# A change to a kernel

A Trainium2 kernel in raw Bass. Each change is traced through the code before it is run; then its result is given, and at the end why.

## The inputs

From the reference program:

~~~python
D_MODEL = 1024
BATCH = 1
SEQ = 256
DEPTH = 2
GRID_W = 64
CTX_LEN = 256
N_EVEN = (DEPTH + 1) // 2
N_ODD = DEPTH // 2
MLSTM_HEADS = 4
MLSTM_DQK = 64
MLSTM_DV = 128
MLSTM_CHUNK = 64
HGRN_HEADS = 4
HGRN_DK = 128
HGRN_DV = 128
HGRN_CHUNK = 32
HYENA_WIDTH = 512
HYENA_GROUPS = 8
HYENA_ORDER = 2
HYENA_EMB = 33
HYENA_FILTER_HIDDEN = 64
HYENA_SHORT = 3
HYENA_TARGET = 1e-2
HYENA_FAST_PCT = 0.3
HYENA_SLOW_PCT = 1.5
RET_HEADS = 4
RET_DQK = 128
RET_DV = 128
RET_CHUNK = 64
ROPE_BASE = 10000.0
N_EXPERTS = 64
TOP_K = 8
EXPERT_HIDDEN = 256
SHARED_HIDDEN = 256
ROUTED_SCALE = 2.5
MOE_BLOCK = 128
DEEPNORM_ALPHA = (2 * DEPTH) ** 0.25
DEEPNORM_BETA = (8 * DEPTH) ** -0.25
EPS = 1e-5
NEG_BIG = -1e30
MLSTM_SPLITS = (MLSTM_HEADS * MLSTM_DQK, MLSTM_HEADS * MLSTM_DQK, MLSTM_HEADS * MLSTM_DV, MLSTM_HEADS * MLSTM_DV, 4 * MLSTM_HEADS)
HGRN_SPLITS = (HGRN_HEADS * HGRN_DK, HGRN_HEADS * HGRN_DV, HGRN_HEADS * HGRN_DK, HGRN_HEADS * HGRN_DK, HGRN_HEADS * HGRN_DV)
~~~

The reference program's inputs, by name, type and shape:

~~~text
x: float32 [1, 256, 1024]
c: float32 [1, 1024]
ctx: float32 [1, 256, 1024]
c_ctx: float32 [1024]
ada_w: float32 [2, 1024, 6144]
ada_b: float32 [2, 6144]
ln_w: float32 [2, 2, 1024]
ln_b: float32 [2, 2, 1024]
even_w_in: float32 [1, 1024, 4112]
mlstm_gate_b: float32 [1, 4, 4]
mlstm_norm_w: float32 [1, 512]
hgrn_lb: float32 [1, 512]
hgrn_norm_w: float32 [1, 512]
even_w_out: float32 [1, 1024, 1024]
odd_w_in: float32 [1, 1024, 3584]
hy_conv_w: float32 [1, 3, 1536]
hy_conv_b: float32 [1, 1536]
hy_f_w1: float32 [1, 33, 64]
hy_f_b1: float32 [1, 64]
hy_f_w2: float32 [1, 64, 64]
hy_f_b2: float32 [1, 64]
hy_f_w3: float32 [1, 64, 64]
hy_f_b3: float32 [1, 64]
hy_f_freq: float32 [1, 64]
hy_f_wout: float32 [1, 64, 2048]
hy_skip: float32 [1, 2, 512]
hy_norm_w: float32 [1, 512]
ret_log_decay: float32 [1, 2, 4]
ret_norm_w: float32 [1, 512]
odd_w_out: float32 [1, 1024, 1024]
router_w: float32 [2, 1024, 64]
router_bias: float32 [2, 64]
exp_w1: float32 [2, 64, 1024, 256]
exp_w3: float32 [2, 64, 1024, 256]
exp_w2: float32 [2, 64, 256, 1024]
sh_w1: float32 [2, 1024, 256]
sh_w3: float32 [2, 1024, 256]
sh_w2: float32 [2, 256, 1024]
~~~

## The kernel

This version passes the check below. Parts that the changes do not touch are left out, as marked.

~~~python
import itertools
import math
from contextlib import ExitStack
from dataclasses import dataclass
import numpy as np
import concourse.bass as bass
from concourse import mybir
P = 128
D = 1024
KT = D // P
T = 512
NT = T // P
CTX = 256
LAT = 256
TW = 512
HEADS = 4
# ... lines 17 to 20 left out
TOPK = 8
# ... lines 22 to 28 left out
DEPTH = 4
# ... lines 30 to 37 left out
HYW = 512
# ... lines 39 to 52 left out
def shape_tables():
    i = np.arange(P)
    ident = np.eye(P, dtype=np.float32)
# ... lines 56 to 60 left out
    slots, half = np.arange(P)[:, None], SB // 2
# ... lines 62 to 111 left out
def new_sem(g, name):
    g.n_sems += 1
    sem = g.nc.alloc_semaphore(f"{name}_{g.n_sems}")
    g.sems.append(sem)
    return sem
# ... lines 117 to 156 left out
class Prefetch:
    def __init__(self, g, take, ctx, name, shape, source):
        self.tile = take(ctx, shape)
        self.loaded, self.source = new_sem(g, f"{name}_loaded"), source
    def start(self, eng):
        eng.dma_start(self.tile[:], self.source).then_inc(self.loaded, 16)
class AdaRows:
    PER_GROUP = 4
    def __init__(self, g, work, slots, bank, rows):
        self.g, self.slots, self.bank, self.rows = g, slots, bank, rows
        self.work = work
        self.pieces = [(i, l, group, part) for i, (l, group) in enumerate(work) for part in range(self.PER_GROUP)]
        self.loaded = [new_sem(g, "ada_w_loaded") for _ in slots]
        self.used, self.copied, self.turned, self.added = (new_sem(g, x) for x in ("ada_w_used", "ada_rows_copied", "ada_turned", "ada_added"))
# ... lines 171 to 183 left out
        bank = self.g.bank[self.bank]
# ... lines 185 to 192 left out
    def copy(self, act, i):
        act.wait_ge(self.used, self.PER_GROUP * (i + 1))
        if i >= len(self.rows):
            act.wait_ge(self.turned, i - len(self.rows) + 1)
        for j in range(4):
            self.g.nc.scalar.activation(self.rows[i % len(self.rows)][32 * j:32 * j + 2], self.g.bank[self.bank][32 * j:32 * j + 2, :],
                                        ACT.Copy).then_inc(self.copied, 1)
    def turn(self, pe, i):
# ... lines 201 to 203 left out
        last.then_inc(self.turned, 1)
    def add(self, dve, i):
        nc, (l, group) = self.g.nc, self.work[i]
        part = slice(group * 16, group * 16 + 16)
        dve.wait_ge(self.turned, i + 1)
        src = self.g.bank[self.bank][:].rearrange("p (c j x) -> p j c x", c=4, x=32)[:, :, :, 0:2]
        nc.vector.tensor_tensor(self.g.mods[:, l, part].rearrange("p (j c) v -> p j c v", j=4), src,
                                self.g.ada_bias[:, l, part].rearrange("p (j c) -> p j c", j=4).unsqueeze(3).broadcast_to([P, 4, 4, 2]), ALU.add).then_inc(self.added, 1)
        dve.wait_ge(self.added, 2 * i + 1)
        scale = {0: 1, 1: 3, 2: 4}[group]
# ... lines 214 to 216 left out
def start_stage(g):
    nc = g.nc
    c_loaded, table_loaded, bias_loaded, h_loaded, act_done, zeroed = (new_sem(g, x) for x in (
        "c_loaded", "tables_loaded", "ada_b_loaded", "h_loaded", "silu_done", "zero_row_ready"))
    with ExitStack() as ctx:
        ring = g.arena.bottom(ctx, [P, 4, 2 * 2048])
        ada = AdaRows(g, [(0, 0)], [ring[:, i] for i in range(4)], 0, [g.ada_rows[:, 0]])
        with nc.Block() as block:
            @block.sync
            def _(sp):
                sp.dma_start(g.c_cols[:], g.dram["c_cols"]).then_inc(c_loaded, 16)
                ada.load(sp)
                sp.dma_start(g.base[:], g.dram["t_base"]).then_inc(table_loaded, 16)
                sp.dma_start(g.ada_bias[:], g.dram["ada_b"].rearrange("l p c -> p l c")).then_inc(bias_loaded, 16)
                sp.dma_start(g.h[:], g.dram["x_all"]).then_inc(h_loaded, 16)
                sp.wait_ge(h_loaded, 16)
            @block.gpsimd
            def _(pool):
                pool.memset(g.zero_row[:], 0.0).then_inc(zeroed, 1)
                pool.memset(g.ada_rows[:], 0.0).then_inc(zeroed, 1)
                pool.wait_ge(zeroed, 2)
            @block.scalar
            def _(act):
                act.wait_ge(c_loaded, 16)
                nc.scalar.activation(g.c_act[:], g.c_cols[:], ACT.Silu).then_inc(act_done, 1)
                act.wait_ge(zeroed, 2)
                ada.copy(act, 0)
            @block.tensor
            def _(pe):
                pe.wait_ge(act_done, 1)
                for n in range(len(ada.pieces)):
                    ada.multiply(pe, n)
                pe.wait_ge(table_loaded, 16)
                ada.turn(pe, 0)
            @block.vector
# ... lines 252 to 264 stand in the diff
        last = g.nc.tensor.matmul(bank[:, j * P:(j + 1) * P], col, g.ident, start=True, stop=True)
# ... lines 266 to 276 stand in the diff
        def _(sp):
            prefetch.start(sp)
# ... lines 279 to 308 stand in the diff
        self.ring = g.arena.bottom(ctx, [P, self.SLOTS, KT, 512])
        self.loaded = [new_sem(g, "w_in_loaded") for _ in range(self.SLOTS)]
        self.next = 0
    def load(self, eng):
        slot = self.next % self.SLOTS
        eng.dma_start(self.ring[:, slot], self.weights[self.groups[self.next]]).then_inc(self.loaded[slot], 16)
        self.next += 1
    def start(self, eng):
        for _ in self.groups[:self.SLOTS]:
            self.load(eng)
def projection_stage(g, weights, jobs, side=None, prefetched=None):
    nc = g.nc
    produced, squashed, act_evac, dve_evac = (new_sem(g, x) for x in ("proj_produced", "proj_sigmoid", "proj_act_evac", "proj_dve_evac"))
    outs = []
    for gi, (_, kind, tiles, dst, fn) in enumerate(jobs):
        for j in (range(4) if kind == "T" else range(len(tiles))):
# ... lines 325 to 332 left out
    with ExitStack() as ctx:
        w_in = prefetched or InputWeights(g, ctx, weights, [w for w, *_ in jobs])
# ... lines 335 to 341 left out
        with nc.Block() as block:
            @block.sync
            def _(sp):
                for gi in range(w_in.next, len(jobs)):
                    if gi >= SLOTS:
                        sp.wait_ge(produced, last_of[gi - SLOTS] + 1)
                    w_in.load(sp)
                if side:
                    side.sync(sp)
            if side:
                @block.gpsimd
                def _(pool):
                    side.load(pool)
            @block.tensor
            def _(pe):
                for n in range(slots):
# ... lines 358 to 361 left out
                    gi, kind, tiles, j, dst, fn = outs[n]
# ... lines 363 to 382 left out
            def _(act):
                for n in range(slots):
# ... lines 385 to 388 left out
                    gi, kind, tiles, j, dst, fn = outs[n]
                    wd = (tiles[-1] + 1 - tiles[0]) * P if kind == "T" else 512
# ... lines 391 to 401 left out
            def _(dve):
                for n in range(slots):
# ... lines 404 to 407 left out
                    gi, kind, tiles, j, dst, fn = outs[n]
                    wd = (tiles[-1] + 1 - tiles[0]) * P if kind == "T" else 512
# ... lines 410 to 432 left out
class EvenSide:
# ... lines 434 to 439 left out
    def __init__(self, g, ctx, s, room, ring):
# ... lines 441 to 446 left out
        self.loaded, self.made, self.activated, self.step, self.turned, self.act_step, self.moved = (new_sem(g, x) for x in (
# ... lines 448 to 453 left out
        self.side_loaded, self.scored, self.rows_made, self.clamped, self.exped, self.weighted, self.read, self.summed = (new_sem(g, x) for x in (
            "mlstm_w_loaded", "scores_ready", "max_rows_ready", "clamped", "exp_ready", "weights_ready", "values_used", "values_summed"))
        self.mstep, self.var_ready, self.rooted, self.normed, self.mix_turned, self.mix_copied = (new_sem(g, x) for x in (
# ... lines 457 to 460 left out
        self.through = lambda h, d: self.first(h, d) + per[d]
        half = {(d, jj): sum(1 for j, *_ in self.pieces[d] if j // 2 == jj) for d in range(2) for jj in range(2)}
        order = [(0, 0), (1, 0), (0, 1), (1, 1)]
        self.weighed = lambda h, d, jj: h * sum(per) + sum(half[x] for x in order[:order.index((d, jj)) + 1])
        self.link = self.mlink = self.plink = None
# ... lines 466 to 648 left out
        link = self.link = self.link or Chain(dve, self.step)
# ... lines 650 to 701 left out
        link = self.plink = self.plink or Chain(dve, self.pstep)
# ... lines 703 to 776 left out
        link, tri = self.mlink, self.g.lower if d else self.g.upper
# ... lines 778 to 787 left out
        nc, link, g = self.g.nc, self.mlink, self.g
# ... lines 789 to 791 left out
        for half in range(2):
# ... lines 793 to 809 left out
        nc, link, st, y = self.g.nc, self.mlink, self.st, self.y[:]
# ... lines 811 to 817 left out
        nc, link, st, y = self.g.nc, self.mlink, self.st, self.y[:]
# ... lines 819 to 825 left out
def norm_stage(g, y, tiles, groups, center, gate, w_name, mix_base, tag, prefetch=None, rows=()):
    nc = g.nc
    nt = len(tiles)
    width = 512 // groups
    loaded, step, rooted, turned, copied, row_ready, row_copied = (new_sem(g, x) for x in (
        "norm_w_loaded", "norm_step", "norm_root", "mix_turned", "mix_copied", "row_ready", "row_copied"))
    with ExitStack() as ctx:
# ... lines 833 to 836 left out
        with nc.Block() as block:
            @block.sync
            def _(sp):
                sp.dma_start(w[:], g.dram[w_name]).then_inc(loaded, 16)
                if prefetch:
                    prefetch.start(sp)
# ... lines 843 to 862 left out
            def _(act):
                def keep_rows(some):
                    for n in some:
                        act.wait_ge(row_ready, n + 1)
                        nc.scalar.activation(rows[n][-1], g.bank[4 + n % 4][:], ACT.Copy).then_inc(row_copied, 1)
                keep_rows(range(min(4, len(rows))))
                act.wait_ge(step, marks["var"])
                nc.scalar.activation(st[:, 1], st[:, 1], ACT.Sqrt).then_inc(rooted, 1)
                keep_rows(range(4, len(rows)))
                for c in range(4):
                    act.wait_ge(turned, c + 1)
                    nc.scalar.activation(g.mix[:, mix_base + c, tiles[0] * P:(tiles[-1] + 1) * P],
                                         g.bank[c][:, 0:nt * P], ACT.Copy).then_inc(copied, 1)
            @block.tensor
            def _(pe):
                for n, (layer, which, v, half, _) in enumerate(rows):
                    if n >= 4:
                        pe.wait_ge(row_copied, n - 3)
                    mod_row_half(g, layer, which, v, half, g.bank[4 + n % 4]).then_inc(row_ready, 1)
                pe.wait_ge(step, marks["gated"])
                for c in range(4):
                    for n in range(nt):
                        last = nc.tensor.transpose(g.bank[c][:, n * P:(n + 1) * P], y[:, n, c * P:(c + 1) * P], g.ident)
                    last.then_inc(turned, 1)
def hgrn_stage(g, s, prefetch):
# ... lines 888 to 892 left out
    (zeroed, turned, k1_ready, scored, masked, located, stated, state_zeroed, out_ready, added) = (new_sem(g, x) for x in (
        "sc_zeroed", "k1_turned", "k1_ready", "hgrn_scored", "hgrn_masked", "s_loc_ready", "state_ready", "state_zeroed",
        "hgrn_out_ready", "hgrn_added"))
    with ExitStack() as ctx:
# ... lines 897 to 903 left out
        with nc.Block() as block:
            @block.gpsimd
            def _(pool):
                pool.memset(sc, 0.0).then_inc(zeroed, 1)
                pool.wait_ge(zeroed, 1)
            @block.sync
            def _(sp):
                prefetch.start(sp)
            @block.tensor
            def _(pe):
                def turn_keys(n):
# ... lines 915 to 921 left out
                    last.then_inc(turned, 1)
# ... lines 923 to 958 left out
            def _(act):
                for n in range(len(seq)):
                    act.wait_ge(turned, n + 1)
                    if n >= 2:
                        act.wait_ge(located, HEADS * TILE_CH * (n - 1))
                    nc.scalar.activation(k1t[n % 2], g.bank[0][:].rearrange("p (h t) -> p h t", h=HEADS), ACT.Copy).then_inc(k1_ready, 1)
# ... lines 965 to 1001 left out
class Norm:
    y: object
    groups: int
    center: bool
    gate: object
    w_name: str
    rows: list
def tail_stage(g, l, tiles, norm, w_out, z, ln, vt, shift, scale):
    nc = g.nc
    nt = len(tiles)
    streams = range(2) if tiles[0] == 0 else range(1)
    v_rows = g.v_dram[l].rearrange("(n p) d -> n p d", p=P)
    (ln_loaded, router_loaded, produced, used, step, rooted, shifted, stored, turned, copied, scored, squashed, row_made, row_copied) = (
        new_sem(g, x) for x in ("ln_loaded", "router_loaded", "y_produced", "y_used", "ln_step", "ln_root", "v_ready", "v_stored", "v_turned",
                                "v_copied", "router_scored", "router_sigmoid", "row_made", "row_copied"))
    gate_rows = row_halves(l, 5, streams, g.mod_row)
# ... lines 1018 to 1024 stand in the diff
        stats, mv, rw = sb("ln_stats", [P, 2, 2, 6]), sb("ln_mv", [P, 4, 4]), sb("router_w", [P, KT, EXPERTS])
        sq, st, nw = (g.arena.bottom(ctx, shape) for shape in ([P, nt, 512], [P, 2, nt, groups], [P, 512]))
        marks = {}
        w = w_out.tile
        with nc.Block() as block:
            @block.sync
            def _(sp):
                sp.dma_start(nw, g.dram[norm.w_name]).then_inc(norm_loaded, 16)
                sp.dma_start(rw[:], g.dram["router_w"][l]).then_inc(router_loaded, 16)
                sp.wait_ge(mix_turned, nt)
                sp.dma_start(ln, g.dram["ln_rows"][l, 0]).then_inc(ln_loaded, 16)
                load_experts(g, sp, l, 0, LOADED_IN_TAIL[l])
                for n in range(nt):
                    sp.wait_ge(shifted, n + 1)
                    sp.dma_start(v_rows[n], vt[:, n]).then_inc(stored, 16)
                sp.wait_ge(stored, 16 * nt)
            @block.vector
            def _(dve):
                link = Chain(dve, step)
                if norm.center:
                    link(nc.vector.tensor_reduce(st[:, 0], flat, AX.X, ALU.add))
                    link(nc.vector.tensor_scalar(st[:, 0], st[:, 0], 1.0 / width, None, ALU.mult))
                    link(nc.vector.tensor_tensor(flat, flat, st[:, 0].unsqueeze(3).broadcast_to([P, nt, groups, width]), ALU.subtract))
                link(nc.vector.tensor_tensor(sq[:], y, y, ALU.mult))
                link(nc.vector.tensor_reduce(st[:, 1], sq.rearrange("p i (n w) -> p i n w", w=width), AX.X, ALU.add))
                link(nc.vector.tensor_scalar(st[:, 1], st[:, 1], 1.0 / width, EPS, ALU.mult, ALU.add))
                marks["norm"] = link.n
                dve.wait_ge(norm_rooted, 1)
                link(nc.vector.reciprocal(st[:, 1], st[:, 1]))
                for n in range(nt):
                    link(nc.vector.tensor_tensor(flat[:, n], flat[:, n], st[:, 1, n].unsqueeze(2).broadcast_to([P, groups, width]), ALU.mult))
                    if n == 0:
                        dve.wait_ge(norm_loaded, 16)
# ... lines 1058 to 1064 stand in the diff
                    for half in range(2):
                        cols = slice(half * 512, (half + 1) * 512)
                        dve.wait_ge(produced, 2 * n + half + 1)
                        nc.vector.tensor_tensor(zz[:, cols], g.bank[(2 * n + half) % 4][:], g.mod_row[:, v, cols], ALU.mult).then_inc(used, 1)
                    dve.wait_ge(used, 2 * n + 2)
                    link(nc.vector.scalar_tensor_tensor(zz, g.h[:, i], ALPHA, zz, ALU.mult, ALU.add))
                    for half in range(2):
                        link(nc.vector.bn_stats(stats[:, n % 2, half], zz[:, half * 512:(half + 1) * 512]))
# ... lines 1073 to 1077 left out
                    link(nc.vector.tensor_scalar(zz, zz, mv[:, n, 0:1], mv[:, n, 2:3], ALU.subtract, ALU.mult))
                    if n == 0:
# ... lines 1080 to 1085 stand in the diff
            def _(pe):
                def output(n, half):
                    u, i = 2 * n + half, tiles[n]
# ... lines 1089 to 1102 left out
                def turn(n):
                    pe.wait_ge(shifted, n + 1)
                    for half in range(2):
                        if n:
                            pe.wait_ge(copied, 2 * (n - 1) + half + 1)
                        for j in range(4):
                            k = 4 * half + j
                            last = nc.tensor.transpose(g.bank[4 + half][:, j * P:(j + 1) * P], vt[:, n, k * P:(k + 1) * P], g.ident)
                        last.then_inc(turned, 1)
                def score(n):
                    i = tiles[n]
                    pe.wait_ge(copied, 2 * n + 2)
# ... lines 1115 to 1132 stand in the diff
                    if n + 1 < nt:
                        output(n + 1, 0)
# ... lines 1135 to 1141 left out
                for n, (layer, which, v, half, _) in enumerate(gate_rows):
                    mod_row_half(g, layer, which, v, half, g.bank[n]).then_inc(row_made, 1)
            @block.scalar
            def _(act):
# ... lines 1146 to 1160 stand in the diff
                    for half in range(2):
                        act.wait_ge(turned, 2 * n + half + 1)
                        nc.scalar.activation(g.xt[:, 4 * half:4 * half + 4, i * P:(i + 1) * P],
                                             g.bank[4 + half][:].rearrange("p (k t) -> p k t", k=4), ACT.Copy).then_inc(copied, 1)
                    act.wait_ge(scored, n + 1)
                    nc.scalar.activation(g.sig[:, n], g.bank[6 + n % 2][:, 0:EXPERTS], ACT.Sigmoid).then_inc(squashed, 1)
# ... lines 1167 to 1173 stand in the diff
        "ln_loaded", "ln_step", "ln_root", "ln_normed", "diag_made", "y_rows_used", "y_rows_added"))
    BY_PE = 5
    BY_DVE = TOPK - BY_PE
    PAIRS = TOPK // 2
    RING = 13
    fetched = [new_sem(g, f"y_fetched{s}") for s in range(RING)]
    rows = y_dram.rearrange("(n p j k) d -> n j p k d", p=P, j=PAIRS, k=2)
# ... lines 1181 to 1184 left out
    sh_down, sh_down_loaded = rest[:, 0:2 * D], new_sem(g, "sh_down_loaded")
    ln, z = (rest[:, (2 + 2 * i) * D:(4 + 2 * i) * D].rearrange("p (a d) -> p a d", a=2) for i in range(2))
    with ExitStack() as ctx:
# ... lines 1188 to 1193 stand in the diff
        with nc.Block() as block:
            @block.sync
            def _(sp):
                load_expert(sp, sh_down, g.dram["experts"][l * (EXPERTS + 1), W13 // PIECE:]).then_inc(sh_down_loaded, 16)
                for u in range(nt * PAIRS):
                    if u >= RING:
                        n, j = (u - RING) // PAIRS, (u - RING) % PAIRS
                        by_pe = min(2 * j + 2, BY_PE)
                        sp.wait_ge(rows_used, n * BY_PE + by_pe)
                        if 2 * j + 2 > BY_PE:
                            sp.wait_ge(rows_added, n * BY_DVE + 2 * j + 2 - BY_PE)
# ... lines 1205 to 1210 stand in the diff
                for n in range(nt):
                    for m in range(2):
                        for half in range(2):
                            nc.tensor.matmul(g.bank[2 * n + half][:], r["sh_hidden"][m][:, n * P:(n + 1) * P],
                                             sh_down[:, m * D + half * 512:m * D + (half + 1) * 512], start=m == 0, stop=False)
                    for k in range(BY_PE):
                        at, count = piece(n, k)
                        pe.wait_ge(fetched[at], count)
                        pe.wait_ge(diag_made, n * BY_PE + k + 1)
                        for half in range(2):
                            last = nc.tensor.matmul(g.bank[2 * n + half][:], diag[:, n * BY_PE + k], ring[:, at, k % 2, half * 512:(half + 1) * 512],
                                                    start=False, stop=k == BY_PE - 1)
                        last.then_inc(rows_used, 1)
            @block.vector
            def _(dve):
                link = Chain(dve, step)
                def gather_up(n):
                    i, zz = tiles[n], z[:, n % 2]
                    v = 1 if i < 2 else 0
                    for k in range(BY_PE, TOPK):
# ... lines 1231 to 1233 left out
                        if k == BY_PE:
                            nc.vector.tensor_scalar(zz, row, gate, None, ALU.mult).then_inc(rows_added, 1)
                        else:
                            nc.vector.scalar_tensor_tensor(zz, row, gate, zz, ALU.mult, ALU.add).then_inc(rows_added, 1)
# ... lines 1238 to 1249 left out
                def scale(n):
# ... lines 1251 to 1253 left out
                    marks["scale", n] = link.n
                def finish(n):
                    zz = z[:, n % 2]
                    dve.wait_ge(normed, n + 1)
# ... lines 1258 to 1264 stand in the diff
                        finish(n - 1)
                    scale(n)
                finish(nt - 1)
            @block.scalar
            def _(act):
                for n in range(nt):
                    for k in range(BY_PE):
                        nc.scalar.activation(diag[:, n * BY_PE + k], g.ident, ACT.Copy, scale=r["gate"][:, n, k:k + 1]).then_inc(diag_made, 1)
                for n in range(nt):
                    act.wait_ge(step, marks["var", n])
                    nc.scalar.activation(mv[:, n, 3:4], mv[:, n, 2:3], ACT.Sqrt).then_inc(rooted, 1)
                    act.wait_ge(step, marks["scale", n])
                    nc.scalar.activation(z[:, n % 2], z[:, n % 2], ACT.Identity, bias=mv[:, n, 3:4], scale=mv[:, n, 2:3]).then_inc(normed, 1)
# ... lines 1278 to 1286 left out
def routing_stage(g, l, tiles, r):
    nc = g.nc
    nt = len(tiles)
    NB = r["max_blocks"]
    (loaded, step, ranked, marked, indexed, listed, laid, weighed) = (new_sem(g, x) for x in (
        "router_loaded", "router_step", "ranks_ready", "slots_marked",
        "slots_indexed", "slot_list_copied", "slots_laid_out", "scores_picked"))
    sh_loaded, sh_up_ready, sh_silu_ready = (new_sem(g, x) for x in ("shared_loaded", "sh_up_ready", "sh_silu_ready"))
# ... lines 1295 to 1324 left out
            def _(sp):
                sp.dma_start(rb, g.dram["router_b"][l]).then_inc(loaded, 16)
                load_expert(sp, shared[:, 0:W13], experts[0, 0:W13 // PIECE]).then_inc(sh_loaded, 16)
                load_experts(g, sp, l, LOADED_IN_TAIL[l], LOADED_IN_ROUTING[l])
# ... lines 1329 to 1421 left out
            def _(act):
                act.wait_ge(sh_up_ready, 1)
                nc.scalar.activation(silu, g.bank[0][:, 0:n_tok], ACT.Silu).then_inc(sh_silu_ready, 1)
                act.wait_ge(indexed, nt)
                nc.scalar.activation(listing, g.bank[4][0:SB, 0:NB], ACT.Copy).then_inc(listed, 1)
            @block.gpsimd
            def _(pool):
                for n in range(nt):
                    pool.wait_ge(step, marks["slot", n])
                    pool.tensor_tensor(in_slot[:, n % 2], in_slot[:, n % 2], val[:, n].unsqueeze(2).broadcast_to([P, TOPK, SB]), ALU.mult).then_inc(marked, 1)
                for n in range(nt):
                    pool.wait_ge(step, marks["picked"])
                    pool.tensor_tensor(onehot[:, n], onehot[:, n], sig[:, n].unsqueeze(1).broadcast_to([P, TOPK, EXPERTS]), ALU.mult).then_inc(weighed, 1)
def blocks_stage(g, l, n_tok, r, v_dram, y_dram):
# ... lines 1436 to 1438 left out
    gathered, stored = ([new_sem(g, f"{x}{q}") for q in range(DEPTH)] for x in ("gathered", "stored"))
# ... lines 1440 to 1446 left out
    with ExitStack() as ctx:
# ... lines 1448 to 1459 left out
        with nc.Block() as block:
            @block.sync
            def _(sp):
                def load(turn, s):
                    e = turn * SLOTS + s
                    end = sp.value_load(r["ends"][0:1, bass.ds(e - SLOTS, 1)], min_val=0, max_val=r["max_blocks"])
                    sp.wait_ge(y_done, end)
                    sp.sem_inc(loads_sent, 1)
                    load_expert(sp, w[:, s], experts[e]).then_inc(loaded[s], 16)
                load_experts(g, sp, l, LOADED_IN_ROUTING[l], SLOTS - 1)
                sp.wait_ge(sh_up_done, 1)
                load_experts(g, sp, l, SLOTS - 1, SLOTS)
                with sp.Fori(1, WHOLE_TURNS) as turn:
                    for s in range(SLOTS):
                        load(turn, s)
                for s in range(LAST_EXPERTS):
                    load(WHOLE_TURNS, s)
            @block.gpsimd
            def _(pool):
# ... lines 1479 to 1486 left out
                def list_scatter(b, p, q, again=True):
                    if again:
                        pool.wait_ge(stored[q], 16 * p)
                        pool.sem_inc(stores_sent, 1)
                    pool.tensor_copy(sidx[q][:], r["scatter"][:, bass.ds(b, 1)]).then_inc(scatter_listed, 1)
                def scatter(b, q):
# ... lines 1493 to 1495 left out
                    pool.indirect_dma_start(y_halves, bass.IndirectOffsetOnAxis(ap=sidx[q][:], axis=0), y[:, q], None,
                                            bounds_check=2 * TOPK * n_tok - 1, oob_is_err=False).then_inc(stored[q], 16)
                def turned(b):
# ... lines 1499 to 1530 left out
                for q in range(DEPTH):
                    pool.wait_ge(stored[q], 16 * turns)
                    pool.sem_inc(all_stored, 1)
            @block.tensor
            def _(pe):
                def turn_hidden(b):
                    pe.wait_ge(hidden_done, b + 1)
                    nc.tensor.transpose(g.bank[2][:, 0:P], hidden, g.ident).then_inc(hid_turned, 1)
# ... lines 1539 to 1585 left out
            def _(act):
                def squash(b):
                    act.wait_ge(up_done, b + 1)
                    act.wait_ge(hidden_done, b)
                    nc.scalar.activation(silu, g.bank[1][:, 0:P], ACT.Silu).then_inc(silu_done, 1)
                act.wait_ge(sh_up_done, 1)
                nc.scalar.activation(sh_silu, g.bank[SHARED_BANK][:, 0:n_tok], ACT.Silu).then_inc(sh_silu_done, 1)
                turns = all_turns(act)
                act.wait_ge(up_done, 1)
                nc.scalar.activation(silu, g.bank[1][:, 0:P], ACT.Silu).then_inc(silu_done, 1)
                for q in range(1, DEPTH):
                    squash(q)
                with act.Fori(1, turns) as p:
                    for q in range(DEPTH):
                        squash(DEPTH * p + q)
            @block.vector
            def _(dve):
# ... lines 1603 to 1613 left out
                def copy_y(b, p, q, again=True):
                    dve.wait_ge(y_done, b + 1)
                    if again:
                        dve.wait_ge(stored[q], 16 * p)
# ... lines 1618 to 1642 left out
                        turn(p, q)
                for q in range(DEPTH):
# ... lines 1645 to 1651 stand in the diff
    max_blocks = most_blocks(n_tok)
    v_dram, y_dram = g.v_dram[l], g.y_dram[0:TOPK * n_tok]
    with ExitStack() as ctx:
        sb = lambda n, shape, dt=F32: ctx.enter_context(nc.sbuf_tensor(f"moe_{n}{l}", shape, dt))
        r = {"max_blocks": max_blocks, "gate": sb("gate", [P, nt, TOPK]), "gather": sb("gather", [P, max_blocks, 2], U32)[:],
             "scatter": sb("scatter", [P, max_blocks], U32)[:], "sh_hidden": (sb("sh_hidden", [P, n_tok])[:], g.xt[:].rearrange("p k t -> p (k t)")[:, KT * T - n_tok:]),
             "turns": sb("turns", [1, 1], mybir.dt.int32), "befores": sb("befores", [1, EXPERTS], mybir.dt.int32), "lasts": sb("lasts", [1, EXPERTS], mybir.dt.int32),
             "ends": sb("ends", [1, EXPERTS], mybir.dt.int32), "w": g.w,
# ... lines 1660 to 1666 stand in the diff
    with ExitStack() as ctx:
        g.mix = g.arena.top(ctx, [P, KT, T])
# ... lines 1669 to 1673 left out
        with ExitStack() as c3:
# ... lines 1675 to 1683 left out
            s["prep"] = [{"k": late[:, 1, 0], "K1": flat(ff), "D1": late[:, 1, 1], "Q1": flat(qkT), "Q2": flat(e[:, 0]), "dend": dend[:, 0]},
                         {"k": flat(g.mod_row), "K1": flat(fb), "D1": flat(e[:, 1]), "Q1": v1.rearrange("p i h c -> p (i h c)")[:, 0:2048], "Q2": flat(o),
                          "dend": dend[:, 1]}]
            ones = new_sem(g, "v_ones")
            with ExitStack() as c4:
                with nc.Block() as block:
                    @block.gpsimd
                    def _(pool):
# ... lines 1692 to 1698 stand in the diff
                projection_stage(g, g.dram["even_w_in"], [
                    (0, "T", allt, lambda j: (qT if j < 2 else kT)[:, j % 2], "q_scale"),
                    (1, "N", allt, lambda j: v1[:, j, :, 0:P], "heads"),
                    (2, "N", allt, lambda j: o[:, j], "sigmoid"),
                    (3, "T", allt, lambda j: q[:, j], "silu"),
                    (5, "T", allt, lambda j: ff[:, j], "sigmoid"),
                    (6, "T", allt, lambda j: fb[:, j], "sigmoid"),
                    (4, "N", allt, lambda j: v[:, j], "copy"),
                    (7, "N", allt, lambda j: hg[:, j], "silu")],
                    lambda ctx: EvenSide(g, ctx, s, room, [late[:, i].rearrange("p a c -> p (a c)") for i in range(2)]), prefetched=w_in)
# ... lines 1709 to 1711 left out
        shift, scale, z = (x.rearrange("p (v d) -> p v d", v=2) for x in (late[:, 1, 1], flat(v), flat(q)))
        norm = Norm(y, HEADS, False, hg, "hgrn_norm_w",
# ... lines 1714 to 1717 left out
class HyenaShifts:
    def __init__(self, g, ctx, u):
        self.g, self.u = g, u
        self.rows = g.nc.dram_tensor("hy_padded", (3, LAT + 2, HYW), F32, kind="Internal").ap()
        last = g.arena.bottom(ctx, [P, 2 * HYW])
# ... lines 1723 to 1727 left out
        self.cleared = new_sem(g, "hy_ends_cleared")
        self.kept = [new_sem(g, "hy_stream_kept") for _ in range(3)]
        self.shifted = [new_sem(g, "hy_shifted") for _ in range(3)]
    def clear_ends(self, eng):
        for row in (0, LAT + 1):
            eng.dma_start(self.rows[:, row], self.g.zero_row[:]).then_inc(self.cleared, 16)
    def move(self, eng, turn, stream):
        rows = self.rows[stream]
        eng.dma_start(rows[1:LAT + 1].rearrange("(i p) c -> p i c", p=P), self.u[:, :, stream]).then_inc(self.kept[stream], 16)
        if turn == 0:
            eng.wait_ge(self.cleared, 32)
        eng.wait_ge(self.kept[stream], 16)
        eng.dma_start(self.prev[stream], rows[0:LAT].rearrange("(i p) c -> p i c", p=P)).then_inc(self.shifted[stream], 16)
        eng.dma_start(self.nxt[stream], rows[2:LAT + 2].rearrange("(i p) c -> p i c", p=P)).then_inc(self.shifted[stream], 16)
class HyenaFilters:
# ... lines 1743 to 1751 left out
    def __init__(self, g, ctx, filt, then, shifts):
# ... lines 1753 to 1758 left out
        self.loaded, self.made, self.stepped, self.sines, self.decayed = (new_sem(g, x) for x in (
# ... lines 1760 to 1762 left out
        self.link = None
# ... lines 1764 to 1769 left out
        for prefetch in self.then:
# ... lines 1771 to 1806 left out
        link = self.link = self.link or Chain(dve, self.stepped)
# ... lines 1808 to 1829 left out
def hyena_stage(g, u, filt, tables, shifts):
    nc = g.nc
    step = new_sem(g, "hy_step")
    uspec, kspec, kcopied, pointed, inv = (new_sem(g, x) for x in (
        "u_spectrum", "k_spectrum", "k_copied", "spec_ready", "conv_ready"))
    with ExitStack() as ctx:
        sb = lambda n, shape: g.arena.bottom(ctx, shape)
        prev, nxt, shifted = shifts.prev, shifts.nxt, shifts.shifted
# ... lines 1838 to 1845 left out
        with nc.Block() as block:
            @block.vector
            def _(dve):
                link = Chain(dve, step)
                def convolve(stream):
                    part = slice(stream * HYW, (stream + 1) * HYW)
                    dve.wait_ge(shifted[stream], 32)
# ... lines 1853 to 1912 left out
            def _(act):
                for order in range(2):
                    for c in range(2):
                        for f in range(2):
                            act.wait_ge(kspec, 4 * order + 2 * c + f + 1)
                            nc.scalar.activation(ker[:, order, c, f], g.bank[4 * order + 2 * c + f][:], ACT.Copy).then_inc(kcopied, 1)
class RetentionSide:
    BANKS, TAIL = 8, 0
    def __init__(self, g, work, decays, q, k):
# ... lines 1922 to 1927 left out
        self.rope_loaded = new_sem(g, "rope_loaded")
# ... lines 1929 to 1931 left out
        self.loaded, self.exped, self.stepped = (new_sem(g, x) for x in ("ret_loaded", "ret_exp", "ret_step"))
        self.link = None
# ... lines 1934 to 1946 left out
    def act(self, act, h):
# ... lines 1948 to 1953 left out
        for d, dst in enumerate((self.decays[:, h], self.back[:, h % 2])):
            self.g.nc.scalar.activation(dst, self.delta[:, d], ACT.Exp, scale=self.lg[:, d, h:h + 1]).then_inc(self.exped, 1)
    def rotate(self, dve, src, i, output):
        nc, link = self.g.nc, self.link
# ... lines 1958 to 1975 left out
        nc, link = self.g.nc, self.link or Chain(dve, self.stepped)
        self.link = link
# ... lines 1978 to 1984 left out
def retention_stage(g, q, k, v, y, e, prefetch):
    nc = g.nc
    turned, copied, scored, weighted, summed, ycopied = (new_sem(g, x) for x in (
        "qk_turned", "qk_copied", "ret_scored", "ret_weighted", "ret_summed", "ret_copied"))
    with ExitStack() as ctx:
        sb = lambda n, shape: g.arena.bottom(ctx, shape)
        qT, kT = sb("qT", [P, HEADS, LAT]), sb("kT", [P, HEADS, T])
        with nc.Block() as block:
            @block.sync
            def _(sp):
                prefetch.start(sp)
# ... lines 1996 to 2008 left out
            def _(pe):
                for h in range(HEADS):
# ... lines 2011 to 2015 left out
                    last.then_inc(turned, 1)
# ... lines 2017 to 2019 left out
                    last.then_inc(turned, 1)
# ... lines 2021 to 2031 left out
            def _(act):
                for h in range(HEADS):
                    act.wait_ge(turned, 2 * h + 1)
                    nc.scalar.activation(qT[:, h], g.bank[2 * (h % 2)][:, 0:LAT], ACT.Copy, scale=float(P) ** -0.5).then_inc(copied, 1)
                    act.wait_ge(turned, 2 * h + 2)
                    nc.scalar.activation(kT[:, h], g.bank[2 * (h % 2) + 1][:], ACT.Copy).then_inc(copied, 1)
            @block.vector
            def _(dve):
                for h in range(HEADS):
                    for j in range(NT):
                        dve.wait_ge(scored, h * NT + j // 2 * 2 + 2)
                        nc.vector.tensor_tensor(e[:, h, j], e[:, h, j], g.bank[2 * (h % 2) + j // 2][:, (j % 2) * LAT:(j % 2 + 1) * LAT], ALU.mult).then_inc(weighted, 1)
                    if h >= 1:
                        finish(dve, h - 1)
                finish(dve, HEADS - 1)
def odd_layer(g):
    nc = g.nc
    allt, lat = list(range(NT)), [2, 3]
    with ExitStack() as ctx:
        g.mix = g.arena.top(ctx, [P, KT, T])
        with ExitStack() as c2:
            sb = lambda n, shape: g.arena.bottom(c2, shape)
            u, filt = sb("hy_u", [P, 2, 3, HYW]), sb("hy_filt", [P, 2, 2, 2, HYW])
            tables = {name: Prefetch(g, g.arena.bottom, c2, f"hy_{name}", shape, g.dram[source]) for name, shape, source in (
                ("conv", [P, 4, 3 * HYW], "hy_conv"), ("dft", [P, 8 * LAT], "t_dft"), ("skip", [P, 2, HYW], "hy_skip"))}
# ... lines 2057 to 2063 stand in the diff
            hyena_stage(g, u[:], filt, tables, shifts)
            norm_stage(g, u[:, :, 2], lat, HYW // GROUP, False, None, "hy_norm_w", 0, "y")
        w_out = Prefetch(g, g.arena.top, ctx, "w_out1", [P, KT, D], g.dram["odd_w_out"])
        pair = g.arena.top(ctx, [P, 2, 2, 512])
        rg, y = pair[:, 0], pair[:, 1]
        with ExitStack() as c2:
# ... lines 2070 to 2072 left out
            projection_stage(g, g.dram["odd_w_in"], [
                (3, "N", lat, lambda j: q[:, j], "copy"),
                (4, "N", allt, lambda j: k[:, j], "copy"),
                (5, "N", allt, lambda j: v[:, j], "copy"),
# ... lines 2077 to 2083 stand in the diff
    g.nc, g.dram, g.n_sems, g.sems = nc, dram, 0, []
    with ExitStack() as ctx:
        sb = lambda n, shape: ctx.enter_context(nc.sbuf_tensor(n, shape, F32))
        g.h = sb("h", [P, NT, D])
        g.xt = sb("xt", [P, KT, T])
# ... lines 2089 to 2091 left out
        g.mods = sb("mods", [P, 2, MODS * KT, 2])
        g.mod_row = sb("mod_row", [P, 2, D])
        g.ident, g.upper, g.lower = (g.base[:, i * P:(i + 1) * P] for i in range(3))
# ... lines 2095 to 2101 left out
        g.bank = [ctx.enter_context(nc.psum_tensor(f"bank{i}", [P, 512], F32)) for i in range(8)]
        g.y_dram = nc.dram_tensor("y_rows", (T * TOPK, D), F32, kind="Internal").ap()
        g.v_dram = [nc.dram_tensor(f"v_tokens{l}", (n, D), F32, kind="Internal").ap() for l, n in enumerate((T, LAT))]
# ... lines 2105 to 2113 left out
        recycle_sems(g)
        moe(g, 0, list(range(NT)))
# ... lines 2116 to 2128 stand in the diff
    i = {k: np.asarray(v) for k, v in i.items()}
    L = 2
# ... lines 2131 to 2136 left out
    ln = np.stack([i["ln_w"], i["ln_b"]], 2)
    a["ln_rows"] = np.broadcast_to(ln[:, :, None], (L, 2, P, 2, D))
    we = i["even_w_in"][0]
    groups, gates = np.concatenate([we[:, :1536], we[:, 1552:]], 1), we[:, 1536:1552]
# ... lines 2141 to 2179 left out
~~~

## The check

Each version is built for the chip and then run in the instruction-level simulator with its race detector on. The run must end, and the outputs must be finite and agree with the reference within bounds. A version can fail by a data race, a semaphore race, a deadlock, NaN or inf, wrong values, a read of memory that it has not written, or a refusal by the build. The simulator fills memory that was never written with NaN and refuses most reads of bytes that still belong to an earlier tile.

## Change 1, to the kernel above

~~~diff
--- before.py
+++ after.py
@@ -252,13 +252,6 @@
             def _(dve):
                 dve.wait_ge(bias_loaded, 16)
                 ada.add(dve, 0)
-def mod_rows(g, l, which):
-    for v in range(2):
-        for k in range(KT):
-            col = g.mods[:, l, which * KT + k, v:v + 1].broadcast_to([P, P])
-            last = g.nc.tensor.matmul(g.bank[4 + 2 * v + k // 4][:, (k % 4) * P:(k % 4 + 1) * P], col, g.ident,
-                                      start=True, stop=True)
-    return last
 def mod_row_half(g, l, which, v, half, bank):
     for j in range(4):
         col = g.mods[:, l, which * KT + 4 * half + j, v:v + 1].broadcast_to([P, P])
@@ -266,11 +259,9 @@
     return last
 def row_halves(l, which, streams, tile):
     return [(l, which, v, half, tile[:, v, half * 512:(half + 1) * 512]) for v in streams for half in range(2)]
-def modulate_stage(g, l, shift, scale, tiles, rows, prefetch):
+def modulate_stage(g, l, shift, scale, prefetch):
     nc = g.nc
-    t0, n = tiles[0] * P, len(tiles) * P
-    streams = [(1, 0, CTX), (0, CTX, T)] if tiles[0] == 0 else [(0, CTX, T)]
-    turned, modulated, row_ready, row_copied = (new_sem(g, x) for x in ("turned", "modulated", "row_ready", "row_copied"))
+    turned, modulated, shifted = (new_sem(g, x) for x in ("turned", "ctx_modulated", "latents_modulated"))
     mods = g.mods[:, l]
     with nc.Block() as block:
         @block.sync
@@ -279,30 +270,24 @@
         @block.tensor
         def _(pe):
             for k in range(KT):
-                if k >= 4:
-                    pe.wait_ge(modulated, len(streams) * (k - 3))
-                for i in tiles:
-                    last = nc.tensor.transpose(g.bank[k % 4][:, i * P:(i + 1) * P], g.h[:, i, k * P:(k + 1) * P], g.ident)
+                if k >= 8:
+                    pe.wait_ge(modulated, k - 7)
+                    pe.wait_ge(shifted, k - 7)
+                for i in range(NT):
+                    last = nc.tensor.transpose(g.bank[k % 8][:, i * P:(i + 1) * P], g.h[:, i, k * P:(k + 1) * P], g.ident)
                 last.then_inc(turned, 1)
-            if rows is not None:
-                mod_rows(g, l, rows).then_inc(row_ready, 1)
         @block.scalar
         def _(act):
             for k in range(KT):
                 act.wait_ge(turned, k + 1)
-                for v, a, b in streams:
-                    nc.scalar.activation(g.xt[:, k, a:b], g.bank[k % 4][:, a:b], ACT.Identity,
-                                         bias=mods[:, shift * KT + k, v:v + 1],
-                                         scale=mods[:, scale * KT + k, v:v + 1]).then_inc(modulated, 1)
+                nc.scalar.activation(g.xt[:, k, 0:CTX], g.bank[k % 8][:, 0:CTX], ACT.Identity,
+                                     bias=mods[:, shift * KT + k, 1:2], scale=mods[:, scale * KT + k, 1:2]).then_inc(modulated, 1)
         @block.vector
         def _(dve):
-            if rows is None:
-                return
-            dve.wait_ge(row_ready, 1)
-            for v in range(2):
-                for half in range(2):
-                    nc.vector.tensor_copy(g.mod_row[:, v, half * 512:(half + 1) * 512],
-                                          g.bank[4 + 2 * v + half][:]).then_inc(row_copied, 1)
+            for k in range(KT):
+                dve.wait_ge(turned, k + 1)
+                nc.vector.tensor_scalar(g.xt[:, k, CTX:T], g.bank[k % 8][:, CTX:T], mods[:, scale * KT + k, 0:1],
+                                        mods[:, shift * KT + k, 0:1], ALU.mult, ALU.add).then_inc(shifted, 1)
 class InputWeights:
     def __init__(self, g, ctx, weights, groups, slots=3):
         self.weights, self.groups, self.SLOTS = weights, groups, slots
@@ -1018,7 +1003,7 @@
     norm_loaded, norm_rooted, mix_turned, mix_copied, mod_ready, mod_copied = (new_sem(g, x) for x in (
         "norm_w_loaded", "norm_root", "mix_turned", "mix_copied", "mod_row_ready", "mod_row_copied"))
     y, groups, rows = norm.y, norm.groups, norm.rows
-    width = 512 // groups
+    width, early = 512 // groups, 2 * len(streams)
     flat = y.rearrange("p i (n w) -> p i n w", w=width)
     with ExitStack() as ctx:
         sb = lambda n, shape: ctx.enter_context(nc.sbuf_tensor(f"{n}{l}", shape, F32))
@@ -1058,7 +1043,7 @@
                     link(nc.vector.tensor_tensor(y[:, n], y[:, n], nw, ALU.mult))
                     link(nc.vector.tensor_tensor(y[:, n], y[:, n], norm.gate[:, n], ALU.mult))
                     marks["mixed", n] = link.n
-                dve.wait_ge(mod_copied, len(rows))
+                dve.wait_ge(mod_copied, early)
                 for n, i in enumerate(tiles):
                     v = 1 if i < 2 else 0
                     zz = z[:, n % 2]
@@ -1080,6 +1065,8 @@
                         dve.wait_ge(ln_loaded, 16)
                     link(nc.vector.tensor_tensor(zz, zz, ln[:, 0], ALU.mult))
                     link(nc.vector.tensor_tensor(g.h[:, i], zz, ln[:, 1], ALU.add))
+                    if n == 0:
+                        dve.wait_ge(mod_copied, len(rows))
                     link(nc.vector.tensor_tensor(vt[:, n], g.h[:, i], scale[:, v], ALU.mult))
                     nc.vector.tensor_tensor(vt[:, n], vt[:, n], shift[:, v], ALU.add).then_inc(shifted, 1)
             @block.tensor
@@ -1115,18 +1102,28 @@
                     for k in range(KT):
                         last = nc.tensor.matmul(g.bank[6 + n % 2][:, 0:EXPERTS], g.xt[:, k, i * P:(i + 1) * P], rw[:, k], start=k == 0, stop=k == KT - 1)
                     last.then_inc(scored, 1)
-                for n, (layer, which, v, half, _) in enumerate(rows):
-                    if n >= 4:
-                        pe.wait_ge(mod_copied, n - 3)
-                    mod_row_half(g, layer, which, v, half, g.bank[4 + n % 4]).then_inc(mod_ready, 1)
-                pe.wait_ge(mod_copied, len(rows))
+                def make_row(n):
+                    layer, which, v, half, _ = rows[n]
+                    if n >= early:
+                        pe.wait_ge(mod_copied, max(early, n - 1))
+                    mod_row_half(g, layer, which, v, half, g.bank[4 + (n if n < early else n % 2)]).then_inc(mod_ready, 1)
+                for n in range(early):
+                    make_row(n)
                 for n in range(2):
+                    if n == 0:
+                        pe.wait_ge(mod_copied, early)
                     turn_mix(n)
                 pe.wait_ge(w_out.loaded, 16)
                 output(0, 0)
                 for n in range(2, nt):
                     turn_mix(n)
+                half_way = (early + len(rows)) // 2
+                for n in range(early, half_way):
+                    make_row(n)
                 output(0, 1)
+                for n in range(half_way, len(rows)):
+                    make_row(n)
+                pe.wait_ge(mod_copied, len(rows))
                 pe.wait_ge(mix_copied, nt)
                 pe.wait_ge(router_loaded, 16)
                 for n in range(nt):
@@ -1146,15 +1143,14 @@
                 def keep_rows(some):
                     for n in some:
                         act.wait_ge(mod_ready, n + 1)
-                        nc.scalar.activation(rows[n][-1], g.bank[4 + n % 4][:], ACT.Copy).then_inc(mod_copied, 1)
-                early = len(rows) * 2 // 3
+                        nc.scalar.activation(rows[n][-1], g.bank[4 + (n if n < early else n % 2)][:], ACT.Copy).then_inc(mod_copied, 1)
                 keep_rows(range(early))
                 act.wait_ge(step, marks["norm"])
                 nc.scalar.activation(st[:, 1], st[:, 1], ACT.Sqrt).then_inc(norm_rooted, 1)
-                keep_rows(range(early, len(rows)))
                 for n, i in enumerate(tiles):
                     act.wait_ge(mix_turned, n + 1)
                     nc.scalar.activation(g.mix[:, 4:8, i * P:(i + 1) * P], g.bank[6 + n % 2][:].rearrange("p (c t) -> p c t", c=4), ACT.Copy).then_inc(mix_copied, 1)
+                keep_rows(range(early, len(rows)))
                 for n, i in enumerate(tiles):
                     act.wait_ge(step, marks[n])
                     nc.scalar.activation(mv[:, n, 3:4], mv[:, n, 2:3], ACT.Sqrt).then_inc(rooted, 1)
@@ -1167,7 +1163,7 @@
                 for n, (*_, tile) in enumerate(gate_rows):
                     act.wait_ge(row_made, n + 1)
                     nc.scalar.activation(tile, g.bank[n][:], ACT.Copy).then_inc(row_copied, 1)
-def expert_residual_stage(g, l, tiles, r, y_dram):
+def expert_residual_stage(g, l, tiles, r, y_dram, out):
     nc = g.nc
     nt = len(tiles)
     (ln_loaded, step, rooted, normed, diag_made, rows_used, rows_added) = (new_sem(g, x) for x in (
@@ -1188,6 +1184,7 @@
         sb = lambda n, shape: ctx.enter_context(nc.sbuf_tensor(f"xln_{n}{l}", shape, F32))
         stats, mv = sb("stats", [P, 2, 2, 6]), sb("mv", [P, 4, 4])
         marks = {}
+        kept, ready = new_sem(g, "out_stored"), new_sem(g, "tile_ready")
         def piece(n, k):
             u = n * PAIRS + k // 2
             return u % RING, 16 * (u // RING + 1)
@@ -1205,6 +1202,11 @@
                     sp.dma_start(ring[:, u % RING], rows[u // PAIRS, u % PAIRS]).then_inc(fetched[u % RING], 16)
                     if u == 0:
                         sp.dma_start(ln, g.dram["ln_rows"][l, 1]).then_inc(ln_loaded, 16)
+                if out is not None:
+                    for n, i in enumerate(tiles):
+                        sp.wait_ge(ready, n + 1)
+                        sp.dma_start(out[0, n * P:(n + 1) * P], g.h[:, i]).then_inc(kept, 16)
+                    sp.wait_ge(kept, 16 * nt)
             @block.tensor
             def _(pe):
                 pe.wait_ge(sh_down_loaded, 16)
@@ -1258,7 +1260,7 @@
                     if n == 0:
                         dve.wait_ge(ln_loaded, 16)
                     link(nc.vector.tensor_tensor(zz, zz, ln[:, 0], ALU.mult))
-                    link(nc.vector.tensor_tensor(g.h[:, tiles[n]], zz, ln[:, 1], ALU.add))
+                    nc.vector.tensor_tensor(g.h[:, tiles[n]], zz, ln[:, 1], ALU.add).then_inc(ready, 1)
                 for n in range(nt):
                     gather_up(n)
                     if n:
@@ -1645,7 +1647,7 @@
                     turn(turns - 1, q, q < DEPTH - 1)
                 copy_y(DEPTH * turns - 1, turns - 1, DEPTH - 1)
                 dve.wait_ge(sh_hidden_done, 1)
-def moe(g, l, tiles):
+def moe(g, l, tiles, out=None):
     nc = g.nc
     nt = len(tiles)
     n_tok = nt * P
@@ -1660,7 +1662,7 @@
              "expert_loaded": g.expert_loaded[l]}
         routing_stage(g, l, tiles, r)
         blocks_stage(g, l, n_tok, r, v_dram, y_dram)
-        expert_residual_stage(g, l, tiles, r, y_dram)
+        expert_residual_stage(g, l, tiles, r, y_dram, out)
 def even_layer(g):
     nc = g.nc
     allt = list(range(NT))
@@ -1692,7 +1694,7 @@
                         pool.memset(v1[:, :, :, P:P + 1], 1.0).then_inc(ones, 1)
                         pool.wait_ge(ones, 1)
                 w_in = InputWeights(g, c4, g.dram["even_w_in"], [0, 1, 2, 3, 5, 6, 4, 7], 2)
-                modulate_stage(g, 0, 0, 1, allt, None, w_in)
+                modulate_stage(g, 0, 0, 1, w_in)
                 rows = [flat(x) for x in (g.mix, q, v)]
                 room = {"B": rows[0][:, 0:2 * T], "a": rows[0][:, 2 * T:4 * T], "m": rows[0][:, 4 * T:6 * T], "ones": rows[0][:, 6 * T:8 * T],
                         "x": rows[1][:, 0:2 * T], "e": rows[1][:, 2 * T:4 * T], "lf": rows[2][:, 0:2 * T]}
@@ -2057,7 +2059,7 @@
             shifts = HyenaShifts(g, c2, u[:])
             with ExitStack() as c3:
                 w_in = InputWeights(g, c3, g.dram["odd_w_in"], list(STREAM_ORDER))
-                modulate_stage(g, 1, 0, 1, allt, 2, w_in)
+                modulate_stage(g, 1, 0, 1, w_in)
                 projection_stage(g, g.dram["odd_w_in"], [
                     (i, "N", lat, (lambda i: lambda j: u[:, j, i])(i), "copy") for i in STREAM_ORDER],
                     lambda ctx: HyenaFilters(g, ctx, filt, tables.values(), shifts), prefetched=w_in)
@@ -2077,7 +2079,7 @@
                 (6, "N", lat, lambda j: rg[:, j], "silu")], lambda _: RetentionSide(g, w_out.tile[:].rearrange("p k d -> p (k d)"), decays, q, k))
             retention_stage(g, q, k, v, y, decays, w_out)
         shift, scale = (g.arena.top(ctx, [P, 1, D]) for _ in range(2))
-        norm = Norm(y, HEADS, True, rg, "ret_norm_w", row_halves(1, 4, range(1), scale) + row_halves(1, 3, range(1), shift))
+        norm = Norm(y, HEADS, True, rg, "ret_norm_w", row_halves(1, 2, range(1), g.mod_row) + row_halves(1, 4, range(1), scale) + row_halves(1, 3, range(1), shift))
         tail_stage(g, 1, lat, norm, w_out, g.arena.top(ctx, [P, 2, D]), pair.rearrange("p a i c -> p a (i c)"), g.h[:, 0:2], shift, scale)
 def build(nc, dram, out):
     g = Net()
@@ -2116,13 +2118,7 @@
         recycle_sems(g)
         odd_layer(g)
         recycle_sems(g)
-        moe(g, 1, [2, 3])
-        stored = new_sem(g, "out_stored")
-        with nc.Block() as block:
-            @block.sync
-            def _(sp):
-                sp.dma_start(out.rearrange("b (i p) d -> p (b i) d", p=P), g.h[:, 2:4]).then_inc(stored, 16)
-                sp.wait_ge(stored, 16)
+        moe(g, 1, [2, 3], out)
 def on_rows(a):
     return np.ascontiguousarray(np.broadcast_to(a[..., None, :, :] if a.ndim > 1 else a[None, None, :], a.shape[:-2] + (P,) + a.shape[-2:] if a.ndim > 1 else (P, 1) + a.shape))
 def layout(i):
~~~

### Trace

1. The hunks in order.
- `mod_rows` (wrote banks 4 to 7) is deleted.
- `modulate_stage` loses `tiles` and `rows`. It uses banks 0 to 7 for k = 0..7. ACT writes `g.xt[:, k, 0:CTX]` and DVE writes `g.xt[:, k, CTX:T]`. The semaphores are `turned`, `modulated` and `shifted`.
- `tail_stage`: `early = 2 * len(streams)`; DVE waits `mod_copied` at `early`, and later at `len(rows)`. `make_row` moves rows to banks 4 to 7, then 4 and 5. ACT does its late copies after the mix copies.
- `expert_residual_stage`: `out`, `kept`, `ready`; the final add leaves the Chain; SP stores per tile.
- `moe`, the layers and `build`: new arguments, layer 1 gets rows `(1, 2, g.mod_row)`, and the final store block goes.

2. Modulate, values. k = 0: PE transposes four tiles into bank 0, and the last increments `turned` to 1. ACT waits 1 and computes scale*x + bias with stream 1 for columns 0:256. DVE waits 1 and computes `ALU.mult, ALU.add` with stream 0 for 256:512. The old `streams` were `(1, 0, CTX)` and `(0, CTX, T)`, so the mapping agrees. k = 4 uses bank 4 and k = 7 uses bank 7. With KT = 8, `if k >= 8` never runs, and no bank is written twice, so no reuse wait is needed.

3. Modulate, operands. The DVE instruction has one PSUM tensor input and two [P, 1] fp32 SBUF scalars, with an SBUF output. One tensor from PSUM is allowed and the scalars share a dtype. The two engines write disjoint columns of `g.xt`.

4. Do ACT and DVE collide in a bank? Both wait only `turned >= k + 1`, then ACT reads `bank[k][:, 0:CTX]` while DVE reads `bank[k][:, CTX:T]`, on all partitions, with nothing between them. The Trainium skill's PSUM page says two engines on one bank and quadrant at once raise a collision on the chip, two reads included. No printed line closes this for hardware. As a memory race it is two reads of disjoint bytes, with the PE write ordered before both by `turned`. Whether the simulator's detector counts such a pair is not shown. PE never writes a bank that is being read: it has moved on to bank k + 1. The point stays open as the main risk.

5. Stage end. `modulated` and `shifted` are never waited for at their last values. The old stage likewise ended on unwaited `modulated` and `row_copied` increments whose data later blocks read, so the block's end has to order them for the checked version to be valid. No new kind of reliance arises.

6. Who writes `g.mod_row` in layer 1 now? Modulate used to. The new `Norm` rows 0 and 1 write `g.mod_row[:, 0]`, with which = 2. Tiles 2 and 3 give v = 0, so stream 1 is not read. `streams` is `range(1)`, `early` = 2, matching those two rows. DVE's `dve.wait_ge(mod_copied, early)` stands before the first product with `g.mod_row`.

7. Layer 0: `early` = 4. Its row list is in left-out lines 1714 to 1717. Layer 0 passed `None` to modulate before, so its list must already have held the gate rows; their place in the order is not printed.

8. Row banks, taking 12 rows in layer 0. Rows 0 to 3 use banks 4 to 7. `turn_mix(0)` writes bank 6 after `pe.wait_ge(mod_copied, early)`, so copies of banks 6 and 7 are done. Row 4 waits max(4, 3) = 4, bank 4. Row 5 waits 4, bank 5. Row 6 waits 5, meaning row 4 is copied, bank 4. Row 11 waits 10, meaning row 9 is copied, bank 5. ACT's expression `4 + (n if n < early else n % 2)` picks the same banks. Layer 1, six rows: row 2 waits 2, bank 4; row 4 waits 3; row 5 waits 4. The later `turn` in banks 4 and 5 comes after `pe.wait_ge(mod_copied, len(rows))`, and `score` in 6 and 7 after `mix_copied, nt`.

9. Can the new order lock up? PE makes the early rows; ACT copies them, then takes the root; DVE normalises and reaches `mixed`. PE turns mixes 0 and 1, does `output(0, 0)`, then the rest of the mixes. ACT's mix copies need only `mix_turned`, and then ACT reaches the late copies. PE's late rows wait on those copies, which lie ahead of every ACT wait on `marks[n]`. `output(0, 1)` falls between the late rows and needs no later copy in its printed part. DVE at n = 0 waits `len(rows)` after `produced` 2; neither PE nor ACT needs DVE's later work to supply the remaining rows. No cycle appears; lines 1089 to 1102 are left out.

10. Are `scale` and `shift` read too soon? Their first read is `link(... scale[:, v], ALU.mult)`, directly below the new `dve.wait_ge(mod_copied, len(rows))`. Later tiles follow it in program order.

11. Residual: the final add now increments `ready` and has no self-wait. It reads `zz = z[:, (n-1) % 2]`. The next writer of that half is `gather_up(n + 1)`, after `scale(n)`, whose `marks["scale", n] = link.n` points to chained work. DVE is strict FIFO, so waiting for a later DVE instruction puts the earlier read behind it. `marks` are taken from `link.n`, so the lost increment shifts ACT's waits consistently.

12. Output store: SP waits `ready` at n + 1, incremented only by DVE in order. Tile 2 goes to `out[0, 0:128]` and tile 3 to `out[0, 128:256]`, as the old rearrange did. `kept` is awaited only at 32, the full total, so partial counts cannot mislead. SP issues these after every fetch, and those fetches do not depend on the stores. In layer 0 `out` is None and `ready` is unawaited, which step 5 covers.

13. Semaphores: modulate loses one, the residual gains two, and `out_stored` in `build` goes; a total cannot be formed. No printed line still calls `mod_rows` or the old `modulate_stage` form.

14. Weighing: waits, banks, values and stores agree. The riskiest new access is the pair of reads in step 4. For the data, `dve.wait_ge(turned, k + 1)` closes it against the PE write; against ACT only the absence of a write speaks. If the detector treats two readers of one bank as a conflict, B comes first and is nearly certain. Otherwise nothing printed fails. The forecast leans towards a pass.

Verdict before the run: it passes the check (chance of passing: 64 in 100).

### Result

The version failed with a data race.

~~~text
PsumBankConflict: PSUM bank conflict (core 0): Activation READ(bank0) and the earlier DVE READ(bank0) both use PSUM bank 0, partitions 0-31, and nothing orders them: the earlier instruction is DVE instruction #3 and engine Activation is only synchronized with DVE instructions through #2.
Prior Instruction I-222 : DVE TensorScalarPtr wait:S[turned_18]>=1 out=[dt.float32@xt_set+256:[[4096, 128], [1, 256]]] in=[dt.float32@bank0_set+256:[[512, 128], [1, 256]], dt.float32@mods_set+16:[[192, 128], [1, 1]], dt.float32@mods_set:[[192, 128], [1, 1]]] op0=AluOpType.mult reverse0=False op1=AluOpType.add reverse1=False apply_transpose=False is_tensor_scalar_addr=False is_scalar_tensor_tensor=False is_tensor_tensor_scan=False negate_second_output=False  update:S[latents_modulated_20]++1
Current Instruction I-204 : ACT Activation wait:S[turned_18]>=1 out=[dt.float32@xt_set:[[4096, 128], [1, 256]]] in=[dt.float32@bank0_set:[[512, 128], [1, 256]], dt.float32@mods_set+1:[[192, 128], [1, 1]], dt.float32@mods_set+17:[[192, 128], [1, 1]], 0] func=ActivationFunctionType.Identity  update:S[ctx_modulated_19]++1
~~~

## Trying a fix

Step 4 found this: at k = 0, ACT I-204 and DVE I-222 both wait only `turned` >= 1 and read bank 0, here in partitions 0-31. DVE must wait for ACT's `modulated` increment of the same k; both engines can still work on different banks.

~~~diff
--- before.py
+++ after.py
@@ -287,4 +287,5 @@
             for k in range(KT):
                 dve.wait_ge(turned, k + 1)
+                dve.wait_ge(modulated, k + 1)
                 nc.vector.tensor_scalar(g.xt[:, k, CTX:T], g.bank[k % 8][:, CTX:T], mods[:, scale * KT + k, 0:1],
                                         mods[:, shift * KT + k, 0:1], ALU.mult, ALU.add).then_inc(shifted, 1)
~~~

`modulated` rises once per k, after ACT has read bank k, so DVE's read of that bank follows it for all eight banks. ACT never waits for DVE, so no cycle arises, and no semaphore or space is added. The remaining risk is a fault hidden behind this one: the order of layer 0's rows is in left-out lines, and the unchained final add is new. Both look sound, so a pass is likely. Chance of passing: 87 in 100.

The patched version passed the check.

The run confirms that ordering DVE after ACT in each bank removes the conflict and that no other fault stood behind it under this check; on a chip the patched version was not run. This cures the fault. "DVE must wait" is too strong: ACT waiting on `shifted` would also order the pair. The patch gives up simultaneous reads of one bank, while the column split stays. The forecast left layer 0's row order to left-out lines.

## Why change 1 failed

The deciding rule, from the message and the Trainium skill's PSUM page, is that two engines on one bank and quadrant need an order, reads against reads and disjoint columns included. Before the change ACT alone read banks 0 to 3 in `modulate_stage`, and DVE read only banks 4 to 7, after `row_ready`.

The hazard is real on a chip too: the page measured ScalarE-read with VectorE-read raising `PSUM_COLLISION`, with mostly wrong data for the colliding readers.

The trace in hindsight. Step 4 found the very pair and the rule and left the point open, but set against it: "As a memory race it is two reads of disjoint bytes". Step 14 repeated it: "against ACT only the absence of a write speaks". Its opening, "waits, banks, values and stores agree", is false for the waits and banks of `modulate_stage`, since no wait orders the two readers of each bank. The lean towards a pass gave weight to the lack of a write and of shared bytes, although the page cited in step 4 counts reads against reads. Whether the detector follows that rule was not printed, as step 4 said; the message shows that it does. The missing wait between ACT and DVE was printed, so the bank conflict itself could be read off before the run.

Step 13's semaphore changes hold: modulate goes from four names to three, the residual gains two and `build` loses one; the kernel's total depends on left-out lines, and nothing turns on it. The row and bank numbers of step 8 hold on recount, taking its 12 rows in layer 0 as given, and the patched version keeps those lines.

To carry over. When a change lets two engines access one PSUM bank, look for waits that order the accesses, directly or through another engine; without that order, accesses to the same bank and quadrant can conflict, and for ScalarE and VectorE this holds even when the bytes are disjoint and neither writes.
